# A change to a kernel

A Trainium2 kernel in raw Bass. Each change is traced through the code before it is run; then its result is given, and at the end why.

## The inputs

From the reference program:

~~~python
D_MODEL = 1024
BATCH = 1
SEQ = 512
DEPTH = 2
POOL_WIDTH = D_MODEL // 4
FOURIER_WIDTH = D_MODEL // 4
ATTN_WIDTH = D_MODEL // 2
POOL_WINDOWS = (2, 4, 8, 16)
N_POOL_GROUPS = len(POOL_WINDOWS)
POOL_GROUP_DIM = POOL_WIDTH // N_POOL_GROUPS
N_FOURIER_GROUPS = 4
FOURIER_GROUP_DIM = FOURIER_WIDTH // N_FOURIER_GROUPS
ATTN_HEADS = 4
ATTN_HEAD_DIM = ATTN_WIDTH // (2 * ATTN_HEADS)
ATTN_V_DIM = 2 * ATTN_HEAD_DIM
Q_BLOCK = 128
D_FF = 2816
IN_COLS = POOL_WIDTH + FOURIER_WIDTH + 3 * ATTN_WIDTH
NORM_EPS = 1e-6
HEAD_DIM = 64
N_HEADS_MOBA = 6
N_HEADS_DIL = 6
N_HEADS_MEM = 4
D_MOBA = N_HEADS_MOBA * HEAD_DIM
D_DIL = N_HEADS_DIL * HEAD_DIM
D_MEM = N_HEADS_MEM * HEAD_DIM
D_MIX = D_MOBA + D_DIL + D_MEM
D_IN = 4 * D_MOBA + 4 * D_DIL + 2 * D_MEM
N_MEM = 256
MOBA_BLOCK = 256
MOBA_TOPK = 3
MOBA_Q_CHUNK = 32
DIL_PATTERNS = ((128, 1), (512, 4), (2048, 16))
ROPE_THETA = 10000.0
EPS = 1e-6
_drawn_inputs = setup_inputs
def setup_inputs(seed=0):
    out = dict(first_inputs(seed))
    for name, value in second_inputs(seed + 1).items():
        if name != "x":
            out[name + "_2"] = value
    return out
def setup_inputs(seed=0):
    import zlib
    import numpy as np
    out = dict(_drawn_inputs(seed))
    spreads = {}
    factors = {'mem_2': 2.718, 'norm_g_2': 8.0, 'mem_norm_g_2': 8.0, 'qk_g_2': 8.0}
    for name, (base, spread) in spreads.items():
        noise = np.random.default_rng([zlib.crc32(name.encode()), seed]).standard_normal(out[name].shape)
        drawn = base * np.exp(spread * noise) if base else spread * noise
        out[name] = __import__('jax').numpy.asarray(drawn.astype(out[name].dtype))
    for name, factor in factors.items():
        out[name] = (out[name] * factor).astype(out[name].dtype)
    return out
~~~

## The kernel

This version passes the check below. Parts that the changes do not touch are left out, as marked.

~~~python
from contextlib import ExitStack
import math
import numpy as np
import concourse.bass as bass
from concourse import mybir
F32 = mybir.dt.float32
F32R = mybir.dt.float32r
ALU = mybir.AluOpType
ACT = mybir.ActivationFunctionType
AX_X = mybir.AxisListType.X
P = 128
D = 1024
T = 512
KB = D // P
TB = T // P
LAYERS = 2
FF = 2816
FB = FF // P
PANEL = 2048
LO_PARTS = 4
EPS = 1e-6
MASKED = -1e30
# ... lines 23 to 29 left out
LAYER2_PANELS = 2 * GROUPS + OUT_PANELS
BASE2 = LAYERS * LAYER1_PANELS
ALL_PANELS = BASE2 + LAYERS * LAYER2_PANELS
# ... lines 33 to 38 stand in the diff
SLOPES = [2.0 ** (-8.0 * (i + 1) / HEADS1) for i in range(HEADS1)]
PAD = 8
WINDOWS = (2, 4, 8, 16)
TOE = 2 * T - P
G_FFN1, G_MIX, G_FFN2, G_POOL, G_HEAD, G_KEEP, G_LAM, NV1 = 0, 8, 16, 24, 26, 30, 31, 32
G_NORM, G_MEM, G_QK, NV2 = 0, 8, 16, 32
C_ID, C_MEAN, C_HALF, C_HEAD, C_EPS = range(5)
NC = 5 * P + 1
# ... lines 47 to 54 left out
    + [("pool", c, None) for c in range(2)]
    + [("four", c, 11 if c else None) for c in range(2)]
)
# ... lines 58 to 63 stand in the diff
NORMED_BEFORE = [sum(u[0] in NORMED for u in MIX_UNITS[:i]) for i in range(NU + 1)]
SPLIT_BEFORE = [sum(u[0] not in WHOLE for u in MIX_UNITS[:i]) for i in range(NU + 1)]
READY_BEFORE = [sum(u[3] is None for u in MIX_UNITS[:i]) for i in range(NU + 1)]
# ... lines 67 to 71 left out
class Stage:
    def __init__(self, l, gi, branch):
        self.l, self.gi, self.branch = l, gi, branch
        self.memory = branch is None
# ... lines 76 to 90 left out
    stage = here if i >= 0 else before
# ... lines 92 to 98 left out
    before = None
# ... lines 100 to 104 left out
        before = here
    for s in range(LAG_Y):
        step(None, before, s, tail)
def shape_constants():
    i = np.arange(P)
    consts = np.zeros((P, NC), np.float64)
# ... lines 111 to 117 left out
    causal = np.where(lag >= 0, 0.0, MASKED)
    count = ((lag <= 128).astype(int) + (lag % 4 == 0) + (lag % 16 == 0)) * (lag >= 0)
    dilated = np.where(count > 0, np.log(np.maximum(count, 1)), MASKED)
# ... lines 121 to 127 left out
    sign = np.where(i % 64 < 32, -1.0, 1.0)[:, None]
    rope = np.stack([np.cos(ang).T[i % 32], sign * np.sin(ang).T[i % 32]], 1)
    c64 = 2 * np.pi * np.outer(np.arange(64), np.arange(64)) / 64
    chan = np.zeros((P, 2, P))
    for g in range(2):
        s = slice(64 * g, 64 * g + 64)
        chan[s, 0, s] = np.cos(c64) / 8
        chan[s, 1, s] = np.sin(c64) / 8
    cs = 2 * np.pi * (np.outer(t, t) % T) / T
    seq = np.stack([np.cos(cs), -np.sin(cs)]) / math.sqrt(T)
    seq = seq.reshape(2, TB, P, T).transpose(0, 2, 1, 3).reshape(2, P, PANEL)
# ... lines 139 to 145 stand in the diff
def build(nc, x, mem, stream, vecs1, vecs2, final_g, lamv, consts, dist, masks, recip, rope, out):
    ctx = ExitStack()
    with ctx:
        def sb(name, shape, dt=F32, stack=ctx):
            return stack.enter_context(nc.sbuf_tensor(name, shape, dt))
        def sem(name):
            return ctx.enter_context(nc.semaphore(name))
        x_sb = sb("x_sb", [P, KB, T])
        h_hi = sb("h_hi", [P, KB, T], F32R)
        h_lo = sb("h_lo", [P, KB, T], F32R)
        raw = sb("raw", [P, 2, PANEL])
        w_hi = sb("w_hi", [P, 2, PANEL], F32R)
        w_lo = sb("w_lo", [P, 2, PANEL], F32R)
        cst = sb("cst", [P, NC])
        v1_all = sb("v1_all", [P, LAYERS * NV1])
        v2_all = sb("v2_all", [P, LAYERS * NV2])
        fin_g = sb("fin_g", [P, KB])
# ... lines 163 to 169 left out
        ms = sb("ms", [P, 2, T])
        guess = sb("guess", [P, 2, T])
        newt = sb("newt", [P, 2, T])
        hraw = sb("hraw", [P, 2, T])
        mx = sb("mx", [P, 2, 2])
        nmx = sb("nmx", [P, 2, 2])
# ... lines 176 to 179 left out
        eps = cst[:, NC - 1:NC]
# ... lines 181 to 186 left out
        first = ExitStack()
# ... lines 188 to 192 left out
        q_sb = sb("q_sb", [P, HEADS1, T], F32, mix)
# ... lines 194 to 201 left out
        bias = sb("bias", [P, 2, TOE], F32, mix)
        dist_sb = sb("dist_sb", [P, TOE], F32, mix)
        prob1 = sb("prob1", [P, 2, 2, T], F32, mix)
# ... lines 205 to 217 left out
        mask = sb("mask", [P, 2, T], F32, two)
# ... lines 219 to 228 left out
        xs = sb("xs", [P, 2, T], F32, two)
        qk = sb("qk", [P, 2, T], F32, two)
# ... lines 231 to 237 stand in the diff
        raw_ready = [sem("raw_ready0"), sem("raw_ready1")]
        hi_split = sem("hi_split")
# ... lines 240 to 267 left out
        bias_ready = sem("bias_ready")
        s_scores = sem("s_scores")
        s_max = sem("s_max")
        s_exp = sem("s_exp")
        s_att = sem("s_att")
        s_tr = sem("s_tr")
        s_thi = sem("s_thi")
# ... lines 275 to 280 stand in the diff
        mem_sum = sem("mem_sum")
        mem_guess = sem("mem_guess")
# ... lines 283 to 297 left out
        t_scores, t_max, t_exp, t_att, t_tr, t_thi = (
# ... lines 299 to 303 left out
        stored = sem("stored")
        block = ctx.enter_context(nc.Block())
# ... lines 306 to 313 stand in the diff
                    sp.dma_start(raw[:, bass.ds(s, 1), :],
                                 stream[bass.ds(2 * i + s, 1)].rearrange("a p n -> p a n")
                                 ).then_inc(raw_ready[s], 16)
            def turn(l, gi, j):
                rot = 12 * l + 2 * (gi - 2) + j
                sp.wait_ge(xs_ready, rot + 1)
                if rot:
                    sp.wait_ge(hn_rot, rot)
                for i in range(4):
                    o, n = 32 * i, 32 * (i ^ 1)
                    sp.dma_start(hraw[o:o + 32, 1, :], xs[n:n + 32, j, :]).then_inc(turned, 16)
            for p in range(BASE2 + 2, ALL_PANELS + SPARE_PANELS):
                sp.wait_ge(lo_split, LO_PARTS * (p - 1))
                sp.dma_start(raw[:, p % 2, :], stream[p]).then_inc(raw_ready[p % 2], 16)
                l, at = divmod(p - BASE2, LAYER2_PANELS)
# ... lines 329 to 331 left out
            for i in range(KB):
                sp.wait_ge(x_ready, 8 * (3 * LAYERS + LAYERS) + DONE_ORDER.index(i) + 1)
                sp.dma_start(out[:, i, :], x_sb[:, i, :]).then_inc(stored, 16)
            sp.wait_ge(stored, 16 * KB)
# ... lines 336 to 346 left out
        def _(pe):
# ... lines 348 to 428 left out
            def mixer1(l, n, p0):
# ... lines 430 to 491 left out
                def fill(s):
# ... lines 493 to 513 left out
                    elif s >= UNITS1:
                        if s == UNITS1:
                            panel(p0 + MIX_PANELS)
                            pe.wait_ge(s_max, u0 + UNITS1)
                            pe.wait_ge(unit_lo, lo0 + NU)
                        for k in range(s - UNITS1, KB - 1 if s == UNITS1 + 5 else s - UNITS1 + 1):
                            if k >= 4:
                                pe.wait_ge(s_y, HEADS1 * l + k - 3)
                            for g in range(2):
                                project(0, g, 1, k, k)
                        if s == UNITS1 + 5:
# ... lines 525 to 531 stand in the diff
                        finish(FILL_STEPS[s], mm)
                pe.wait_ge(unit_lo, lo0 + BEFORE1)
                u0 = UNITS1 * l
                for s in range(UNITS1 + 6):
                    if s < UNITS1:
                        h, b = units1[s]
                        if s >= 1:
                            pe.wait_ge(s_max, u0 + s)
                        for j in range(2):
                            r, c = slice(64 * j, 64 * j + 64), slice(P * b, P * b + P)
                            mm = pe.matmul(ps[:, j, :], q_sb[r, h, c], k_sb[r, h, :], start=True, stop=True)
                        mm.then_inc(s_scores, 1)
                    if 3 <= s <= UNITS1 + 2:
# ... lines 545 to 550 left out
                                              att1[:, u % 2, P * kb:P * kb + P], const(C_ID))
                        mm.then_inc(s_tr, 1)
                    if s >= 5 and (s - 5) % 2 == 1 and s - 5 < UNITS1:
# ... lines 554 to 560 stand in the diff
                            mm = pe.matmul(ps[:, 6 + h % 2, q], v_sb[:, kb, c], at_sb[:, kb, q],
                                           start=kb == 0, stop=kb == TB - 1)
                        mm.then_inc(s_o, 1)
# ... lines 564 to 570 stand in the diff
                                  start=False, stop=True).then_inc(s_osum, 1)
                    fill(s)
                project_out(p0 + MIX_PANELS, 1, lambda k: pe.wait_ge(s_y, HEADS1 * l + k - 3),
# ... lines 574 to 576 left out
            def mem_chunk(c, p, act_hi, act_lo, width):
# ... lines 578 to 610 left out
            def attention_step(here, before, s, produce):
                unit = lagged(here, before, s, 0)
                if unit:
# ... lines 614 to 618 left out
                    elif not stage.memory:
                        pe.wait_ge(t_exp if u == 0 and before.memory else t_max, stage.u0 + u)
# ... lines 621 to 631 left out
                if unit:
# ... lines 633 to 638 left out
                    for h in range(2):
                        for kb in range(stage.widths[u] // P):
                            if stage.memory:
                                n = 256 * h + P * kb
                                dst, src = ps[:, 2 + u % 2, n:n + P], att2[:, h, 256 * (u % 2) + P * kb:256 * (u % 2) + P * kb + P]
# ... lines 644 to 698 left out
            def stack2(l):
# ... lines 700 to 703 left out
                for c in range(4):
                    pe.wait_ge(x_ready, 8 * n + DONE_ORDER.index(c) + 1)
# ... lines 706 to 731 left out
                def tail(s):
# ... lines 733 to 735 left out
                    if s == 0:
                        panel(p0 + 2 * GROUPS)
                        pe.wait_ge(t_max, UNITS2 * (l + 1))
# ... lines 739 to 746 left out
                        for g in range(2):
                            project(1, g, 1, Y_ORDER[s - 2], s - 2)
# ... lines 749 to 758 stand in the diff
                mixer_p0 = p0 + FFN_PANELS
                mixer1(l, 3 * l + 1, mixer_p0)
# ... lines 761 to 764 left out
        def _(act):
            def split(p, s):
                act.wait_ge(raw_ready[s], 8 * (p - s) + 16)
                for half in range(2):
                    c = slice(PANEL // 2 * half, PANEL // 2 * (half + 1))
                    act.activation(w_hi[:, s, c], raw[:, s, c], ACT.Copy).then_inc(hi_split, 1)
# ... lines 771 to 784 stand in the diff
                w = slice(0, width)
                act.activation(guess[:, :, w], ms[:, :, w], ACT.Abs_reciprocal_sqrt)
                act.drain()
# ... lines 788 to 794 stand in the diff
                    act.activation(slot, x_sb[:, DONE_ORDER[i], :], ACT.Square).then_inc(square_ready, 1)
                def high(i):
                    m = DONE_ORDER[i]
                    act.activation(h_hi[:, m, :], x_sb[:, m, :], ACT.Copy,
                                   scale=gain[:, m:m + 1]).then_inc(h_hi_ready, 1)
                if h_used:
                    for i in range(KB - 2):
                        act.wait_ge(x_ready, 8 * n + i + 1)
                        square(i)
                    act.wait_ge(panel_done, last_panel + 1)
                for i in range(KB):
                    act.wait_ge(x_ready, 8 * n + i + 1)
# ... lines 807 to 812 stand in the diff
                    square(i)
                act.wait_ge(mean_ready, n + 1)
                guesses(ps[:, SUM_BANK, :], T, guess_ready)
            def gained2(n, gain, last_panel, h_used):
                def square(i):
                    act.activation(y[:, i, :], x_sb[:, DONE_ORDER[i], :], ACT.Square).then_inc(square_ready, 1)
                def high(i):
                    m = DONE_ORDER[i]
                    act.activation(h_hi[:, m, :], x_sb[:, m, :], ACT.Copy,
                                   scale=gain[:, m:m + 1]).then_inc(h_hi_ready, 1)
# ... lines 823 to 833 left out
            def feed_forward(F, p0, odd, before_two=False):
                def two_silu(i):
                    for e in range(2):
                        split_after(p0 + 2 * i + e, (odd + e) % 2)
                        act.wait_ge(gate_in, FB * F + 2 * i + e + 1)
                        act.activation(hraw[:, e, :], hraw[:, e, :], ACT.Silu).then_inc(silu_ready, 1)
                if F == 0:
                    two_silu(0)
                    act.wait_ge(in_two, 16)
                    act.activation(mem_sqs[:], mem_sb[:], ACT.Square).then_inc(mem_sq, 1)
# ... lines 844 to 849 left out
                    act.activation(newt[:, 1, 0:256], guess[:, 1, 0:256], ACT.Square).then_inc(mem_guess, 1)
# ... lines 851 to 853 left out
                for d in range(DOWN_PANELS - 1):
                    split_after(pd + d, (odd + d) % 2)
                    if before_two and d == 7:
                        load_memory()
                        act.dma_start(mask[:].rearrange("p a n -> p (a n)"), masks).then_inc(in_two, 16)
                        act.dma_start(rope_sb[:].rearrange("p a n -> p (a n)"), rope).then_inc(in_two, 16)
            def mixer1(l, p0):
                act.dma_start(dist_sb[:], dist).then_inc(in_mix, 16)
                act.dma_start(rec_sb[:].rearrange("p a n -> p (a n)"), recip).then_inc(in_mix, 16)
                def unit_high(i):
                    kind, c, bank, ends = MIX_UNITS[i]
# ... lines 865 to 870 left out
                    src, scale = hraw[:, i % 2, :] if kind in NORMED else ps[:, bank, :], 1.0
                    if kind == "a":
                        dst = apad[:, c, PAD:PAD + T]
                    elif kind in ("f", "yf"):
                        dst = f_hi[:, c, :]
                    elif kind == "fc":
                        dst = fc_hi[:, c, :]
                    elif kind == "four":
                        dst = h_hi[:, 2 + c, :]
                    else:
                        dst, scale = h_hi[:, c, :], gain1(l, G_POOL)[:, c:c + 1]
                    act.activation(dst, src, ACT.Copy, scale=scale).then_inc(unit_hi, 1)
                for i in range(BEFORE1):
                    kind, c, bank, ends = MIX_UNITS[i]
                    if (kind, c) == ("v", 0):
                        split_after(p0 + 7, 0)
                    if ends is not None and (kind, c) != ("a", 1):
                        split_after(p0 + ends, (ends + 1) % 2)
                    if kind not in WHOLE:
                        unit_high(i)
# ... lines 891 to 897 stand in the diff
                act.wait_ge(unit_lo, NU * l + BEFORE1)
                for s in range(UNITS1 + 7):
                    if s - 1 in FILL_STEPS:
                        unit_high(FILL_STEPS[s - 1])
                    if s >= 6 and (s - 6) % TB == TB - 1 and s - 6 < UNITS1:
                        h = (s - 6) // TB
                        act.wait_ge(s_o, 2 * (HEADS1 * l + h + 1))
                        act.activation(sq[:, 0, :], ps[:, 6 + h % 2, :], ACT.Square).then_inc(s_osq, 1)
# ... lines 906 to 916 stand in the diff
                            head_bias(s // TB + 1)
                    if 3 <= s <= UNITS1 + 2:
# ... lines 919 to 921 left out
                        if b % 2 == 0 and h:
                            act.wait_ge(s_o, 2 * (HEADS1 * l + h) - 1 + b // 2)
# ... lines 924 to 929 stand in the diff
                            split_after(p0 + ends, (ends + 1) % 2)
                    if s == 4:
# ... lines 932 to 934 left out
            def head_norm_in(j, bank, width, gain):
                w = slice(0, width)
                g = v2_all[:, bass.ds(gain, 1)]
                act.activation(xs[:, j, w], ps[:, bank, w], ACT.Copy, scale=g)
                act.activation(sq[:, j, w], ps[:, bank, w], ACT.Square).then_inc(hn_in, 1)
            def mean_square(i, j, bank, width):
                w = slice(0, width)
                act.wait_ge(hn_mm, i + 1)
                act.activation(ms[:, j, w], ps[:, bank, w], ACT.Identity, bias=eps).then_inc(hn_ms, 1)
            def query_out(l, gi):
                G = GROUPS * l + gi
                act.wait_ge(chunk_ready, 2 * G + 1)
                act.activation(sq[:, 0, :], ps[:, 6, :], ACT.Square).then_inc(hn_in, 1)
                act.wait_ge(hn_out, G)
                act.activation(xs[:, 0, :], ps[:, 6, :], ACT.Copy,
                               scale=v2_all[:, bass.ds(NV2 * l + G_QK + 2 * gi, 1)]).then_inc(xs_ready, 1)
            def key_out(l, gi):
                p = BASE2 + LAYER2_PANELS * l + 2 * gi
                act.wait_ge(panel_done, p + 1)
                act.activation(xs[:, 1, :], ps[:, 4, :], ACT.Copy,
                               scale=v2_all[:, bass.ds(NV2 * l + G_QK + 2 * gi + 1, 1)]).then_inc(xs_ready, 1)
                act.activation(sq[:, 1, :], ps[:, 4, :], ACT.Square).then_inc(hn_in, 1)
# ... lines 957 to 961 left out
            def attention_step(here, before, s, produce):
# ... lines 963 to 966 left out
                if unit:
# ... lines 968 to 972 left out
                    if stage.memory:
                        src = ps[:, 2 + u % 2, :].rearrange("p (h k n) -> p h k n", h=2, k=2)
                    else:
                        src = ps[:, 2:4, 0:P * kbs].rearrange("p h (k n) -> p h k n", k=kbs)
                    act.activation(pt[:, :, 0:kbs, P * b:P * b + P], src, ACT.Copy).then_inc(t_thi, 1)
                unit = lagged(here, before, s, LAG_ATT)
                if unit and not unit[0].memory:
# ... lines 980 to 983 left out
                    for h in range(2):
                        ins = act.activation(att2[:, h, w], prob2[:, h, w], ACT.Copy, scale=rsum[:, u % 2, h:h + 1])
                    ins.then_inc(t_att, 1)
                unit = lagged(here, before, s, 0)
                if unit:
                    stage, u = unit
                    act.wait_ge(t_max, stage.u0 + u + 1)
                    for h in range(2):
                        if stage.memory:
                            w, src = slice(256 * (u % 2), 256 * (u % 2) + 256), ps[:, h, 0:256]
# ... lines 994 to 1000 stand in the diff
                    key_out(here.l, here.gi + 1)
                if here and here.last and s == 0:
                    second_split(here.l, here.gi)
                if here and not here.memory and s == 4:
                    act.wait_ge(v_tr, 7 * here.l + here.gi)
                    for h in range(2):
                        c = slice(64 * h, 64 * h + 64)
                        ins = act.activation(vp[:, :, h, c], ps[:, 5, :].rearrange("p (t n) -> p t n", t=TB)[:, :, c],
                                             ACT.Copy)
                    ins.then_inc(v_thi, 1)
# ... lines 1011 to 1023 left out
            def stack2(l):
# ... lines 1025 to 1030 left out
                qk = NV2 * l + G_QK
# ... lines 1032 to 1038 left out
                act.activation(hraw[:, 1, 0:256], ps[:, 3, 0:256], ACT.Copy).then_inc(v_in, 1)
# ... lines 1040 to 1051 left out
                act.activation(y[:, 2:4 - l, :], att2[:, n, :], ACT.Square).then_inc(scale_guess, 1)
# ... lines 1053 to 1058 left out
                for h in range(2):
                    ins = act.activation(
                        vm[:, :, :, h, 64 * h:64 * h + 64],
                        ps[:, 4, :].rearrange("p (t c n) -> p t c n", t=2, c=2)[:, :, :, 64 * h:64 * h + 64], ACT.Copy)
                ins.then_inc(v_thi, 1)
                act.wait_ge(panel_done, p0 + 4)
                split(p0 + 5, 1)
                query_out(l, 2)
                run_stages(l, attention_step, producer)
                for j in range(OUT_PANELS - (l + 1 < LAYERS)):
# ... lines 1069 to 1086 stand in the diff
                feed_forward(2 * l, p0, 0)
                gained(3 * l + 1, gain1(l, G_MIX), p0 + FFN_PANELS - 1, 0)
                mixer1(l, p0 + FFN_PANELS)
                gained(3 * l + 2, gain1(l, G_FFN2), p2 - 1, 0, True)
                feed_forward(2 * l + 1, p2, 1, l + 1 == LAYERS)
                if l + 1 < LAYERS:
                    gained(3 * l + 3, gain1(l + 1, G_FFN1), p2 + FFN_PANELS - 1, 1)
            for l in range(LAYERS):
                stack2(l)
# ... lines 1096 to 1103 stand in the diff
                                         op0=ALU.subtract, op1=ALU.mult, reverse0=True)
                dve.drain()
            def remainder(dst, src, hi):
                return dve.tensor_tensor(dst, src, hi.bitcast(F32), ALU.subtract)
            def low(n, i, gain):
                m = DONE_ORDER[i]
                dve.wait_ge(h_hi_ready, 8 * n + i + 1)
                dve.scalar_tensor_tensor(out=h_lo[:, m, :], in0=x_sb[:, m, :], scalar=gain[:, m:m + 1],
                                         in1=h_hi[:, m, :].bitcast(F32), op0=ALU.mult,
                                         op1=ALU.subtract).then_inc(h_ready, 1)
            def add_squares(n):
# ... lines 1115 to 1121 left out
                dve.tensor_tensor(sq[:, 0, :], ps[:, 7, :], sq[:, 0, :], ALU.add).then_inc(square_sum, 1)
            def add_squares2(n, weighted):
                def add(out, i, acc, w):
# ... lines 1125 to 1128 left out
                for i, m in enumerate(DONE_ORDER):
# ... lines 1130 to 1134 left out
                    else:
# ... lines 1136 to 1138 left out
                        ins = add(y[:, 0, :] if last else ps[:, 6, :], i, ps[:, 6, :], None)
                    dve.drain()
                ins.then_inc(square_sum, 1)
            def update(done, scale, n=None, gain=None, lag=1):
                for i in range(KB + lag):
                    if i < KB:
                        m = DONE_ORDER[i]
                        dve.wait_ge(*done(i))
                        dve.scalar_tensor_tensor(out=x_sb[:, m, :], in0=ps[:, m, :], scalar=scale, in1=x_sb[:, m, :],
                                                 op0=ALU.mult, op1=ALU.add).then_inc(x_ready, 1)
# ... lines 1149 to 1152 left out
            def feed_forward(n, F, p0, o0, next_n, next_gain):
                dve.wait_ge(guess_ready, n + 1)
                newton(T)
                def two_gated(i):
                    for e in range(2):
                        dve.wait_ge(panel_done, p0 + 2 * i + e + 1)
                        c = bass.ds(2 * i + e, 1)
                        dve.tensor_tensor(hraw[:, e, :], ps[:, 2 * e, :], rstd, ALU.mult).then_inc(gate_in, 1)
                        dve.tensor_tensor(sq[:, e, :], ps[:, 2 * e + 1, :], rstd, ALU.mult).then_inc(gate_up_out, 1)
# ... lines 1162 to 1168 left out
                if n == 0:
# ... lines 1170 to 1175 left out
                    dve.tensor_tensor(mem_sqs[:, 0, 0:256], mem_sqs[:, 0, 0:256], mem_sqs[:, 0, 256:512],
                                      ALU.add).then_inc(mem_sq, 1)
# ... lines 1178 to 1201 left out
            def pool_block(l, c):
# ... lines 1203 to 1227 left out
                remainder(m_lo[:, c, :], hraw[:, c, :], m_hi[:, c, :]).then_inc(pooled, 1)
            def mixer1(l, n, p0):
# ... lines 1230 to 1235 left out
                def unit_done(i):
                    kind, c, bank, ends = MIX_UNITS[i]
# ... lines 1238 to 1241 left out
                def unit_whole(i):
                    kind, c, bank, ends = MIX_UNITS[i]
                    src = ps[:, bank, :]
                    unit_done(i)
                    if kind == "v":
# ... lines 1247 to 1253 stand in the diff
                    kind, c, bank, ends = MIX_UNITS[i]
                    src = ps[:, bank, :]
                    if kind in NORMED:
                        unit_done(i)
                        src = hraw[:, i % 2, :]
                        dve.scalar_tensor_tensor(out=src, in0=ps[:, bank, :], scalar=1.0, in1=rstd,
# ... lines 1260 to 1262 left out
                    if kind == "a":
                        ins = dve.memset(tick[:], 0.0)
                    elif kind in ("f", "yf"):
                        ins = remainder(f_lo[:, c, :], src, f_hi[:, c, :])
                    elif kind == "fc":
                        ins = remainder(fc_lo[:, c, :], src, fc_hi[:, c, :])
                    elif kind == "four":
                        ins = remainder(h_lo[:, 2 + c, :], src, h_hi[:, 2 + c, :])
                    else:
                        ins = dve.scalar_tensor_tensor(out=h_lo[:, c, :], in0=src,
                                                       scalar=v1_all[:, NV1 * l + G_POOL + c:NV1 * l + G_POOL + c + 1],
                                                       in1=h_hi[:, c, :].bitcast(F32), op0=ALU.mult, op1=ALU.subtract)
                    ins.then_inc(unit_lo, 1)
                for i in range(BEFORE1):
                    kind, c, bank, ends = MIX_UNITS[i]
# ... lines 1278 to 1287 left out
                u0 = UNITS1 * l
                for s in range(UNITS1 + 8):
                    if s < UNITS1:
                        h, b = units1[s]
                        dve.wait_ge(s_scores, u0 + s + 1)
                        if b == 0:
                            dve.wait_ge(bias_ready, HEADS1 * l + h + 1)
                        if s >= 2:
# ... lines 1296 to 1306 stand in the diff
                        if u >= 2:
                            dve.wait_ge(s_tr, u0 + u - 1)
                        h, b = units1[u]
                        first = ssum[:, u % 2, 0:1]
                        dve.reciprocal(rsum[:, u % 2, 1:2], ssum[:, u % 2, 1:2])
                        dve.tensor_scalar(dg[:, h, P * b:P * b + P], const(C_ID), first, first, ALU.mult, ALU.mult)
                        dve.drain()
                        dve.scalar_tensor_tensor(out=rsum[:, u % 2, 0:1], in0=rsum[:, u % 2, 1:2], scalar=nlam_all[:, l:l + 1],
                                                 in1=first, op0=ALU.mult, op1=ALU.mult)
                        dve.drain()
                        dve.scalar_tensor_tensor(out=att1[:, u % 2, :], in0=prob1[:, u % 2, 1, :],
                                                 scalar=rsum[:, u % 2, 0:1], in1=prob1[:, u % 2, 0, :],
# ... lines 1319 to 1330 stand in the diff
                        remainder(h_lo[:, 4 + h, :], hraw[:, 0, :], h_hi[:, 4 + h, :]).then_inc(s_y, 1)
                project_out(p0 + MIX_PANELS, 18 * l + KB - 1, n + 1, v1_all[:, NV1 * l + G_FFN2:NV1 * l + G_FFN2 + KB])
            def head_root(G, width):
                dve.wait_ge(hn_guess, G + 1)
                newton(width, 2)
            def head_norm(width, scales, dst):
                w = slice(0, width)
                for j in range(2):
                    ins = dve.scalar_tensor_tensor(out=dst[:, j, w], in0=xs[:, j, w], scalar=scales[j],
                                                   in1=guess[:, j, w], op0=ALU.mult, op1=ALU.mult)
                ins.then_inc(hn_out, 1)
            def attention_step(here, before, s, produce):
                unit = lagged(here, before, s, 0)
                if unit:
                    stage, u = unit
                    b, w = u % TB, slice(0, stage.widths[u])
# ... lines 1347 to 1360 stand in the diff
                        ins = dve.tensor_tensor(y[:, 6 + c, :], ps[:, 2 + c, :], scale2[:], ALU.mult)
                    ins.then_inc(gate_raw, 1)
                if here and s == 4 and not here.last:
# ... lines 1364 to 1370 stand in the diff
                    o = 256 * (u % 2) if stage.memory else 0
                    w = slice(o, o + stage.widths[u])
                    dve.wait_ge(t_exp, stage.u0 + u + 1)
                    if stage.memory and u >= 2:
                        dve.wait_ge(t_tr, stage.u0 + u - 1)
                    ins = dve.reciprocal(rsum[:, u % 2, :], ssum[:, u % 2, :])
                    if stage.memory:
                        dve.drain()
                        for h in range(2):
                            ins = dve.tensor_scalar(att2[:, h, w], prob2[:, h, w], rsum[:, u % 2, h:h + 1], None, ALU.mult)
                        ins.then_inc(t_att, 1)
                    else:
                        ins.then_inc(t_rsum, 1)
# ... lines 1384 to 1395 left out
            def head_ms(i, j, bank):
                dve.wait_ge(hn_mm, i + 1)
                dve.tensor_tensor(ms[:, j, :], ps[:, bank, :], eps2[:], ALU.add).then_inc(hn_ms, 1)
            def producer(l, gi):
# ... lines 1400 to 1402 left out
                def rotate(j):
# ... lines 1404 to 1407 left out
                    dve.tensor_tensor(xs[:, j, :], xs[:, j, :], hraw[:, 1, :], ALU.add).then_inc(hn_rot, 1)
                def step(s):
# ... lines 1410 to 1417 left out
                    if s == (4 if more else STEPS - 1):
                        dve.wait_ge(panel_done, p_gv + 1)
                        dve.tensor_tensor(hraw[:, 0, :], ps[:, 4, :], scale2[:], ALU.mult).then_inc(v_in, 1)
# ... lines 1421 to 1431 left out
            def stack2(l):
# ... lines 1433 to 1439 left out
                if l == 0:
                    dve.tensor_scalar(prob2[:, 1, :], ps[:, 6, :], EPS, None, ALU.add)
                    dve.drain()
                    dve.scalar_tensor_tensor(out=prob2[:, 0, :], in0=prob2[:, 1, :], scalar=EPS, in1=ps[:, 4, :],
                                             op0=ALU.mult, op1=ALU.add).then_inc(scale_in, 1)
                else:
                    dve.tensor_scalar(prob2[:, 0, :], ps[:, 6, :], EPS, None, ALU.add).then_inc(scale_in, 1)
# ... lines 1447 to 1477 left out
                if l + 1 < LAYERS:
                    dve.wait_ge(t_o, GROUPS * (l + 1))
                    memory_norm(l + 1)
                    dve.memset(vm[:], 0.0)
                    project_out(p0 + 2 * GROUPS, 18 * LAYERS + OUT_PANELS * l, n + 1,
# ... lines 1483 to 1489 stand in the diff
            dve.wait_ge(lam_exp, 1)
            e = hraw[:, 1, 8:12].rearrange("p (l n) -> p l n", l=LAYERS)
            dve.tensor_tensor(nlam_all[:], e[:, :, 1], e[:, :, 0], ALU.subtract)
            dve.drain()
            dve.tensor_tensor(nlam_all[:], nlam_all[:],
                              v1_all[:].rearrange("p (l n) -> p l n", l=LAYERS)[:, :, G_LAM], ALU.subtract)
            for l in range(LAYERS):
                heads = v1_all[:, NV1 * l + G_HEAD:NV1 * l + G_HEAD + HEADS1]
# ... lines 1498 to 1508 stand in the diff
                dve.drain()
                feed_forward(3 * l, 2 * l, p0, 18 * l, 3 * l + 1, v1_all[:, NV1 * l + G_MIX:NV1 * l + G_MIX + KB])
                mixer1(l, 3 * l + 1, p0 + FFN_PANELS)
                if l + 1 < LAYERS:
                    after = v1_all[:, NV1 * (l + 1) + G_FFN1:NV1 * (l + 1) + G_FFN1 + KB]
# ... lines 1514 to 1522 left out
def weight_stream(inp, const):
    out = np.zeros((ALL_PANELS + SPARE_PANELS, P, PANEL), np.float32)
    at = 0
# ... lines 1526 to 1530 left out
        both = np.stack([gate.reshape(D, FB, P), up.reshape(D, FB, P)], 2).reshape(D, 2 * FF)
# ... lines 1532 to 1555 left out
        for branch in range(2):
# ... lines 1557 to 1564 left out
def kernel(**inputs):
# ... lines 1566 to 1571 left out
    vecs1 = [np.concatenate([
# ... lines 1573 to 1575 left out
    vecs2 = [np.concatenate([
# ... lines 1577 to 1598 left out
~~~

## The check

Each version is built for the chip and then run in the instruction-level simulator with its race detector on. The run must end, and the outputs must be finite and agree with the reference within bounds. A version can fail by a data race, a semaphore race, a deadlock, NaN or inf, wrong values, a read of memory that it has not written, or a refusal by the build. The simulator fills memory that was never written with NaN and refuses most reads of bytes that still belong to an earlier tile.

## Change 1, to the kernel above

~~~diff
--- before.py
+++ after.py
@@ -33,6 +33,7 @@
 SPARE_PANELS = 2
 DOWN_ORDER = [4, 5, 6, 7, 0, 1, 2, 3]
 DONE_ORDER = [0, 1, 4, 6, 7, 5, 2, 3]
+X_PAIRS = [0, 4, 6, 2]
 SUM_BANK = 4
 HEADS1 = 4
 UNITS1 = HEADS1 * TB
@@ -58,6 +59,7 @@
 BEFORE1 = 20
 MIX_UNITS = [(kind, c, i % 4 if i < BEFORE1 else 2 + c, ends) for i, (kind, c, ends) in enumerate(MIX_ORDER)]
 FILL_STEPS = {5: 20, 7: 21, 8: 22, 9: 23, 10: 24, 11: 25}
+NORM_STEPS = {UNITS1 + 1: 0, UNITS1 + 2: 1, UNITS1 + 4: 2, UNITS1 + 7: 3}
 WHOLE = ("q", "k", "v")
 NORMED = ("a", "f")
 NU = len(MIX_UNITS)
@@ -139,7 +141,7 @@
     f = np.float32
     return {
         "consts": consts.astype(f), "dist": dist.astype(f),
-        "masks": np.stack([causal, dilated], 1).reshape(P, 2 * TOE).astype(f),
+        "masks": np.stack([-causal, -dilated], 1).reshape(P, 2 * TOE).astype(f),
         "recip": recip.reshape(P, 2 * T).astype(f), "rope": rope.reshape(P, 2 * T).astype(f),
         "chan": chan.reshape(P, 2 * P).astype(f), "seq": seq.astype(f),
     }
@@ -231,7 +233,8 @@
         prob2 = sb("prob2", [P, 2, T], F32, two)
         two.close()
         ps = ctx.enter_context(nc.psum_tensor("ps", [P, 8, 512], F32))
-        in_x = sem("in_x")
+        in_x = [sem(f"in_x{i}") for i in range(len(X_PAIRS))]
+        in_cst = sem("in_cst")
         in_small = sem("in_small")
         in_mix = sem("in_mix")
         in_two = sem("in_two")
@@ -275,6 +278,8 @@
         s_o = sem("s_o")
         s_osq = sem("s_osq")
         s_osum = sem("s_osum")
+        s_oms = sem("s_oms")
+        s_oraw = sem("s_oraw")
         s_oguess = sem("s_oguess")
         s_y = sem("s_y")
         mem_sq = sem("mem_sq")
@@ -306,8 +311,10 @@
         units1 = [(h, b) for h in range(HEADS1) for b in range(TB)]
         @block.sync
         def _(sp):
-            for s in range(2):
-                sp.dma_start(raw[:, s, :], stream[s]).then_inc(raw_ready[s], 16)
+            sp.dma_start(raw[:, 0, :], stream[0]).then_inc(raw_ready[0], 16)
+            for i, m in enumerate(X_PAIRS):
+                sp.dma_start(x_sb[:, m:m + 2, :], x.rearrange("p (k n) -> p k n", k=KB)[:, m:m + 2, :]).then_inc(in_x[i], 16)
+            sp.dma_start(raw[:, 1, :], stream[1]).then_inc(raw_ready[1], 16)
             with sp.Fori(1, BASE2 // 2 + 1) as i:
                 for s in range(2):
                     sp.wait_ge(lo_split, LO_PARTS * (2 * i + s - 1))
@@ -525,7 +532,7 @@
                             panel(p0 + MIX_PANELS + 1)
                             for g in range(2):
                                 if g:
-                                    pe.wait_ge(s_oguess, HEADS1 * (l + 1))
+                                    pe.wait_ge(s_oms, HEADS1 * (l + 1))
                                 for k in range(KB - 1):
                                     project(1, g, 0, k, k)
                     if s in FILL_STEPS:
@@ -554,7 +561,7 @@
                         h, b = units1[s - 5]
                         pe.wait_ge(s_thi, u0 + s - 4)
                         if h and b == 1:
-                            pe.wait_ge(s_oguess, HEADS1 * l + h)
+                            pe.wait_ge(s_oms, HEADS1 * l + h)
                         q = slice(P * (b - 1), P * (b + 1))
                         for kb in range(TB):
                             c = slice(P * h, P * h + P)
@@ -564,7 +571,7 @@
                     if s >= 6 and (s - 6) % TB == TB - 1 and s - 6 < UNITS1:
                         h = (s - 6) // TB
                         if h:
-                            pe.wait_ge(s_y, HEADS1 * l + h)
+                            pe.wait_ge(s_oraw, (HEADS1 - 1) * l + h)
                         pe.matmul(ps[:, 7 - h % 2, :], const(C_EPS), dg[:, h, :], start=True, stop=False)
                         pe.wait_ge(s_osq, HEADS1 * l + h + 1)
                         pe.matmul(ps[:, 7 - h % 2, :], const(C_HEAD), sq[:, 0, :],
@@ -749,10 +756,11 @@
                 run_stages(l, attention_step, producer, beside_last, tail)
                 project_out(p0 + 2 * GROUPS, 0, lambda i: pe.wait_ge(y_ready, 8 * l + i + 1), Y_ORDER,
                             (KB - 1, STEPS - 2, 0, 0))
-            pe.wait_ge(in_small, 16 * 5)
+            pe.wait_ge(in_small, 16 * 4)
             pe.wait_ge(lam_in, 1)
             pe.matmul(ps[:, 7, 0:4], newt[0:64, 0, 0:P], hraw[0:64, 0, 0:4],
                       start=True, stop=True).then_inc(lam_mm, 1)
+            pe.wait_ge(in_cst, 16)
             for l in range(LAYERS):
                 p0 = LAYER1_PANELS * l
                 feed_forward(3 * l, 2 * l, p0, 0)
@@ -771,14 +779,10 @@
             def split_after(p, s):
                 act.wait_ge(panel_done, p + 1)
                 split(p + 2, s)
-            def guesses(src, width, done, whole=False):
+            def guesses(src, width, done):
                 w = slice(0, width)
-                if whole:
-                    act.activation(guess[:, 0, w], src, ACT.Abs_reciprocal_sqrt)
-                    act.activation(ms[:, 0, w], src, ACT.Copy)
-                else:
-                    act.activation(guess[:, 0, w], src, ACT.Abs_reciprocal_sqrt, bias=eps)
-                    act.activation(ms[:, 0, w], src, ACT.Identity, bias=eps)
+                act.activation(guess[:, 0, w], src, ACT.Abs_reciprocal_sqrt, bias=eps)
+                act.activation(ms[:, 0, w], src, ACT.Identity, bias=eps)
                 act.drain()
                 act.activation(newt[:, 0, w], guess[:, 0, w], ACT.Square).then_inc(done, 1)
             def pair_guesses(width):
@@ -788,7 +792,7 @@
                 act.activation(newt[:, :, w], guess[:, :, w], ACT.Square).then_inc(hn_guess, 1)
             def gain1(l, at):
                 return v1_all[:, NV1 * l + at:NV1 * l + at + KB]
-            def gained(n, gain, last_panel=None, odd=0, h_used=False):
+            def gained(n, gain, last_panel=None, odd=0, h_used=False, begin=False):
                 def square(i):
                     slot = (sq[:, 0, :], sq[:, 1, :], hraw[:, 0, :], hraw[:, 1, :],
                             ps[:, 4, :], ps[:, 6, :], ps[:, 7, :], ps[:, 5, :])[i]
@@ -807,6 +811,8 @@
                     high(i)
                     if i < 4 and not h_used:
                         square(i)
+                if begin:
+                    split(1, 1)
                 if last_panel is not None:
                     split_after(last_panel, odd)
                 for i in range(KB - 2 if h_used else 4, KB):
@@ -891,7 +897,12 @@
                 def head_bias(h):
                     if h >= 2:
                         act.wait_ge(s_max, UNITS1 * l + TB * (h - 1))
-                    act.activation(bias[:, h % 2, :], dist_sb[:], ACT.Copy, scale=-SLOPES[h]).then_inc(bias_ready, 1)
+                    act.activation(bias[:, h % 2, :], dist_sb[:], ACT.Copy, scale=SLOPES[h]).then_inc(bias_ready, 1)
+                def head_guess(h):
+                    act.drain()
+                    act.activation(guess[:, h % 2, :], ms[:, h % 2, :], ACT.Abs_reciprocal_sqrt)
+                    act.drain()
+                    act.activation(newt[:, h % 2, :], guess[:, h % 2, :], ACT.Square).then_inc(s_oguess, 1)
                 u0 = UNITS1 * l
                 act.wait_ge(in_mix, 32 * l + 32)
                 head_bias(0)
@@ -906,11 +917,15 @@
                     if s >= 7 and (s - 7) % TB == TB - 1 and s - 7 < UNITS1:
                         h = (s - 7) // TB
                         act.wait_ge(s_osum, HEADS1 * l + h + 1)
-                        guesses(ps[:, 7 - h % 2, :], T, s_oguess, whole=True)
+                        if h >= 2:
+                            act.wait_ge(s_y, HEADS1 * l + h - 1)
+                        act.activation(ms[:, h % 2, :], ps[:, 7 - h % 2, :], ACT.Copy).then_inc(s_oms, 1)
+                        if h >= 2 and s > UNITS1 + 2:
+                            head_guess(h)
                     if s < UNITS1:
                         act.wait_ge(s_max, u0 + s + 1)
                         for j in range(2):
-                            ins = act.activation(prob1[:, s % 2, j, :], prob1[:, s % 2, j, :], ACT.Exp,
+                            ins = act.activation(prob1[:, s % 2, j, :], prob1[:, s % 2, j, :], ACT.Exp, scale=-1.0,
                                                  bias=nmx[:, s % 2, j:j + 1], accum_out=ssum[:, s % 2, j:j + 1])
                         ins.then_inc(s_exp, 1)
                         if s % TB == 0 and s // TB + 1 < HEADS1:
@@ -924,6 +939,11 @@
                         act.activation(at_sb[:, :, P * b:P * b + P],
                                        ps[:, 4 + u % 2, :].rearrange("p (k n) -> p k n", k=TB),
                                        ACT.Copy).then_inc(s_thi, 1)
+                    if s == UNITS1:
+                        head_guess(0)
+                        head_guess(1)
+                    if s == UNITS1 + 2:
+                        head_guess(2)
                     if s - 1 in FILL_STEPS:
                         ends = MIX_UNITS[FILL_STEPS[s - 1]][3]
                         if ends is not None:
@@ -994,7 +1014,8 @@
                         else:
                             w = slice(0, stage.widths[u])
                             src = prob2[:, h, w]
-                        ins = act.activation(prob2[:, h, w], src, ACT.Exp, bias=nmx[:, u % 2, h:h + 1],
+                        ins = act.activation(prob2[:, h, w], src, ACT.Exp, scale=1.0 if stage.memory else -1.0,
+                                             bias=nmx[:, u % 2, h:h + 1],
                                              accum_out=ssum[:, u % 2, h:h + 1])
                     ins.then_inc(t_exp, 1)
                 if here and not here.last and s == 0:
@@ -1069,18 +1090,18 @@
                     split_after(p0 + 2 * GROUPS + j, j % 2)
             def load_memory():
                 act.dma_start(memn[:].rearrange("p k n -> p (k n)"), mem).then_inc(in_two, 16)
-            act.dma_start(x_sb[:].rearrange("p k n -> p (k n)"), x).then_inc(in_x, 16)
-            for dst, src in ((cst, consts), (v1_all, vecs1), (v2_all, vecs2), (fin_g, final_g)):
+            for dst, src in ((v1_all, vecs1), (v2_all, vecs2), (fin_g, final_g)):
                 act.dma_start(dst[:], src).then_inc(in_small, 16)
             act.dma_start(hraw[0:64, 1, 0:8], lamv).then_inc(in_small, 16)
+            act.dma_start(cst[:], consts).then_inc(in_cst, 16)
             act.dma_start(mem_sb[:].rearrange("p k n -> p (k n)"), mem).then_inc(in_two, 16)
-            for s in range(2):
-                split(s, s)
             act.wait_ge(lam_mm, 1)
             act.activation(hraw[:, 1, 8:12], ps[:, 7, 0:4], ACT.Exp).then_inc(lam_exp, 1)
-            act.wait_ge(in_small, 16 * 5)
+            split(0, 0)
+            act.wait_ge(in_small, 16 * 4)
             act.wait_ge(gains_ready, 1)
-            gained(0, gain1(0, G_FFN1))
+            act.wait_ge(in_cst, 16)
+            gained(0, gain1(0, G_FFN1), begin=True)
             for l in range(LAYERS):
                 p0 = LAYER1_PANELS * l
                 p2 = p0 + LAYER1_PANELS - FFN_PANELS
@@ -1096,8 +1117,8 @@
         @block.vector
         def _(dve):
             rstd = guess[:, 0, :]
-            def newton(width, slots=1):
-                at = (slice(None), slice(0, slots), slice(0, width))
+            def newton(width, slots=1, first=0):
+                at = (slice(None), slice(first, first + slots), slice(0, width))
                 dve.scalar_tensor_tensor(out=newt[at], in0=ms[at], scalar=0.5, in1=newt[at], op0=ALU.mult, op1=ALU.mult)
                 dve.drain()
                 dve.scalar_tensor_tensor(out=guess[at], in0=newt[at], scalar=1.5, in1=guess[at],
@@ -1247,7 +1268,7 @@
                         ins = dve.tensor_scalar(v_sb[:, c, :], src, tok_rstd[:, c:c + 1], None, ALU.mult)
                     else:
                         ins = dve.scalar_tensor_tensor(out=(q_sb if kind == "q" else k_sb)[:, c, :], in0=src,
-                                                       scalar=0.125 if kind == "q" else 1.0,
+                                                       scalar=-0.125 if kind == "q" else 1.0,
                                                        in1=rstd, op0=ALU.mult, op1=ALU.mult)
                     ins.then_inc(unit_lo, 1)
                 def unit_low(i):
@@ -1296,11 +1317,10 @@
                             dve.wait_ge(s_att, u0 + s - 1)
                         dve.memset(tick[:], 0.0)
                         for j in range(2):
-                            dve.tensor_tensor_reduce(prob1[:, s % 2, j, :], ps[:, j, :],
-                                                     bias[:, h % 2, T - P - P * b:2 * T - P - P * b],
-                                                     1.0, -3e38, ALU.add, ALU.max, mx[:, s % 2, j:j + 1])
-                        dve.drain()
-                        dve.tensor_scalar(nmx[:, s % 2, :], mx[:, s % 2, :], -1.0, None, ALU.mult).then_inc(s_max, 1)
+                            ins = dve.tensor_tensor_reduce(prob1[:, s % 2, j, :], ps[:, j, :],
+                                                           bias[:, h % 2, T - P - P * b:2 * T - P - P * b],
+                                                           1.0, 3e38, ALU.add, ALU.min, nmx[:, s % 2, j:j + 1])
+                        ins.then_inc(s_max, 1)
                     if 1 <= s <= UNITS1:
                         u = s - 1
                         dve.wait_ge(s_exp, u0 + u + 1)
@@ -1319,12 +1339,17 @@
                                                  op0=ALU.mult, op1=ALU.add).then_inc(s_att, 1)
                     if s - 1 in FILL_STEPS:
                         unit_low(FILL_STEPS[s - 1])
-                    if s >= 8 and (s - 8) % TB == TB - 1 and s - 8 < UNITS1:
-                        h = (s - 8) // TB
+                    if s >= 6 and (s - 6) % TB == TB - 1 and s - 6 < UNITS1 - TB:
+                        h = (s - 6) // TB
+                        dve.wait_ge(s_o, 2 * (HEADS1 * l + h + 1))
+                        dve.tensor_copy(q_sb[:, h, :], ps[:, 6 + h % 2, :]).then_inc(s_oraw, 1)
+                    if s in NORM_STEPS:
+                        h = NORM_STEPS[s]
                         dve.wait_ge(s_oguess, HEADS1 * l + h + 1)
-                        newton(T)
-                        dve.scalar_tensor_tensor(out=hraw[:, 0, :], in0=ps[:, 6 + h % 2, :], scalar=v1_all[:, NV1 * l + G_HEAD + h:NV1 * l + G_HEAD + h + 1],
-                                                 in1=rstd, op0=ALU.mult, op1=ALU.mult)
+                        newton(T, first=h % 2)
+                        src = q_sb[:, h, :] if h < HEADS1 - 1 else ps[:, 6 + h % 2, :]
+                        dve.scalar_tensor_tensor(out=hraw[:, 0, :], in0=src, scalar=v1_all[:, NV1 * l + G_HEAD + h:NV1 * l + G_HEAD + h + 1],
+                                                 in1=guess[:, h % 2, :], op0=ALU.mult, op1=ALU.mult)
                         dve.drain()
                         dve.tensor_copy(h_hi[:, 4 + h, :], hraw[:, 0, :])
                         dve.drain()
@@ -1347,14 +1372,16 @@
                     dve.wait_ge(t_scores, stage.u0 + u + 1)
                     if stage.memory:
                         dve.tensor_reduce(mx[:, u % 2, :], ps[:, 0:2, w], AX_X, ALU.max)
+                        dve.drain()
+                        dve.tensor_scalar(nmx[:, u % 2, :], mx[:, u % 2, :], -1.0, None, ALU.mult).then_inc(t_max, 1)
                     else:
                         dve.wait_ge(t_att, stage.u0 + u - (u == 0 and before.memory))
                         dve.memset(tick[:], 0.0)
                         for h in range(2):
-                            dve.tensor_tensor_reduce(prob2[:, h, w], ps[:, h, w], mask[:, stage.branch, T - P - P * b:T],
-                                                     1.0, -3e38, ALU.add, ALU.max, mx[:, u % 2, h:h + 1])
-                    dve.drain()
-                    dve.tensor_scalar(nmx[:, u % 2, :], mx[:, u % 2, :], -1.0, None, ALU.mult).then_inc(t_max, 1)
+                            ins = dve.tensor_tensor_reduce(prob2[:, h, w], ps[:, h, w],
+                                                           mask[:, stage.branch, T - P - P * b:T],
+                                                           1.0, 3e38, ALU.add, ALU.min, nmx[:, u % 2, h:h + 1])
+                        ins.then_inc(t_max, 1)
                 if here and here.memory and s == 0:
                     dve.wait_ge(panel_done, BASE2 + LAYER2_PANELS * here.l + 4)
                     for c in range(2):
@@ -1364,7 +1391,7 @@
                     G = GROUPS * here.l + here.gi + 1
                     head_ms(2 * G + 1, 1, 7)
                 if here and s == 6 and not here.last:
-                    head_norm(T, (0.125, 1.0), qk)
+                    head_norm(T, (-0.125, 1.0), qk)
                 unit = lagged(here, before, s, LAG_ATT)
                 if unit:
                     stage, u = unit
@@ -1483,7 +1510,7 @@
                                 v2_all[:, NV2 * (l + 1) + G_NORM:NV2 * (l + 1) + G_NORM + KB])
                 else:
                     project_out(p0 + 2 * GROUPS, 18 * LAYERS + OUT_PANELS * l)
-            dve.wait_ge(in_small, 16 * 5)
+            dve.wait_ge(in_small, 16 * 4)
             dve.memset(newt[0:64, 0, 0:P], 1.0)
             dve.drain()
             dve.tensor_tensor(hraw[0:64, 0, 0:4], hraw[0:64, 1, 0:4], hraw[0:64, 1, 4:8], ALU.mult).then_inc(lam_in, 1)
@@ -1498,11 +1525,12 @@
                 dve.tensor_scalar(heads, heads, v1_all[:, NV1 * l + G_KEEP:NV1 * l + G_KEEP + 1], None, ALU.mult)
             dve.tensor_tensor(fin_sq[:], fin_g[:], fin_g[:], ALU.mult)
             dve.tensor_tensor(fin_g2[:], fin_g[:], v2_all[:, G_NORM:G_NORM + KB], ALU.mult).then_inc(gains_ready, 1)
-            dve.wait_ge(in_x, 16)
-            for i in range(KB):
+            for i, m in enumerate(DONE_ORDER):
+                dve.wait_ge(in_x[X_PAIRS.index(m // 2 * 2)], 16)
                 dve.engine_nop().then_inc(x_ready, 1)
-            for i in range(KB):
-                low(0, i, v1_all[:, G_FFN1:G_FFN1 + KB])
+                if i:
+                    low(0, i - 1, v1_all[:, G_FFN1:G_FFN1 + KB])
+            low(0, KB - 1, v1_all[:, G_FFN1:G_FFN1 + KB])
             add_squares(0)
             for l in range(LAYERS):
                 p0 = LAYER1_PANELS * l
~~~

### Trace

1. Hunks in diff order.
- Constants: `X_PAIRS`, and `NORM_STEPS` = {17:0, 18:1, 20:2, 23:3}.
- Host masks are negated.
- Semaphores: `in_x` becomes four, and `in_cst`, `s_oms` and `s_oraw` are new.
- SP loads panel 0, four x pairs, then panel 1.
- PE: `s_oguess` waits become `s_oms`. The `s_y` wait before the head sum becomes `s_oraw`. `in_small` falls to 64, with an `in_cst` wait.
- ACT: `guesses` loses `whole`; `gained` gains `begin`. The bias sign flips and `head_guess` is new. The mean square goes to `ms[:, h % 2]`, and both Exps take a scale.
- ACT prologue: x leaves the queue, cst gets its own semaphore, and the splits move.
- DVE: `newton` takes `first`. The q scale is negated. The reduction becomes min straight into `nmx`. The raw head is copied to `q_sb`, and the norms move. In layer 2 the negated mask and q scale enter, and the x loop interleaves with `low`.

2. x loads. DONE_ORDER 0,1,4,6,7,5,2,3 gives `m // 2 * 2` = 0,0,4,6,6,4,2,2, all in `X_PAIRS` = [0,4,6,2]. Each pair m, m+1 is loaded once, so blocks 0..7 are covered. Each `in_x[i]` gets one 16, so its full count means landed data. `engine_nop().then_inc(x_ready, 1)` follows the wait, so ACT reads of block m are ordered.

3. Does the interleaved DVE loop stall? At i=1, `x_ready` is 2 and `low(0,0)` waits `h_hi_ready` 1, which ACT's `high(0)` gives after `x_ready` 1. At i=7, `low(0,6)` needs `high(6)`, which needs `x_ready` 7. The last `low(0,7)` comes after `x_ready` 8. ACT's `split(1, 1)` between its fourth and fifth blocks waits only `raw_ready[1]` >= 16, which SP issues unconditionally. `hi_split` still counts panel 0 and then panel 1. No cycle.

4. Small inputs: vecs1, vecs2, final_g and lamv make four, so 64 is exact. The lambda matmul reads `newt` and `hraw`, not cst. ACT waits `in_cst` before `guesses` uses `eps`, and PE waits before its layers. DVE's later `const(C_ID)` comes after `guess_ready`, hence after ACT's wait. `hraw[:, 1]` is overwritten by a square only after `gains_ready`, which DVE raises after reading the exponentials.

5. Signs, layer 1. q is scaled by -0.125 and bias is +slope*dist, so `prob1` = -(score - slope*dist). Min from 3e38 gives -max = `nmx`. `scale=-1.0` with bias `nmx` gives exp(score - max). In layer 2 a masked entry was very negative and is now very positive, and it still vanishes. Layer 2: masks are negated, q is -0.125 in `head_norm(T, (-0.125, 1.0), qk)`, and Exp takes -1.0 for non-memory stages. Memory stages keep max, negation and +1.0. Their q norm lies in left-out lines, untouched by the diff, and the printed `head_norm` at s == 6 prepares group gi+1, so it serves the branches.

6. Does dropping the DVE drain before `s_max` expose anything? The increment sits on the second reduction. VectorE is strict FIFO, so its completion covers the first; ACT, the reader of `nmx`, waits on it. Overwriting slot s%2 needs Exp of s-2, and DVE waited `s_exp` u0+s-1 at step s-1. Layer 2 likewise waits `t_exp` for earlier units.

7. `q_sb` as a destination. DVE copies head h at s = 9, 13, 17. PE scores of head 0 read it at s 0..3, and DVE has waited `s_scores` beyond those. Heads 1 and 2 end at s 7 and 11. Shapes are [P, T] on both sides, and PSUM to SBUF is legal on VectorE. The norm reads it at steps 17, 18 and 20, with intervening drains in `newton`. Layer 1 refills it later on the same engine. The region overlaid on it by `two` is loaded only in the last feed-forward.

8. PSUM banks 6 and 7. Head 0: o in 6, sum in 7. Head 1's o in 7 at PE s=10 waits `s_oms` 4l+1, after ACT's step-10 copy. Head 1's sum goes to bank 6 at s=13 and waits `s_oraw` 3l+1, raised at DVE 9. Head 2's o in 6 at s=14 waits `s_oms` 2. Head 2's sum in 7 at s=17 waits `s_oraw` 2, from DVE 13. Head 3's o in 7 at s=18 waits `s_oms` 3. Its sum in 6 at s=21 waits `s_oraw` 3, from DVE 17. For l=1, 3+h matches three increments per layer. `project` with g=1 waits `s_oms` 4(l+1), which frees bank 6; the banks inside `project` are left out, but the old wait freed that same sum bank.

9. Can ACT and DVE be in one bank together? After `s_o` 2(4l+h+1), ACT does `act.activation(sq[:, 0, :], ps[:, 6 + h % 2, :], ACT.Square)`. DVE does `dve.tensor_copy(q_sb[:, h, :], ps[:, 6 + h % 2, :])` on the same wait. Nothing orders these two reads. The Trainium skill's PSUM page says two engines reading one bank and quadrant collide on the chip, reads against reads included. The bytes themselves have no conflict, as neither writes. Whether the simulator's detector counts two reads is not shown. This stays an open exposure; on silicon it is a real one.

10. Schedule of the tail.
- ACT: ms0 at 10, ms1 at 14, guesses 0 and 1 at 16, ms2 at 18 after `s_y` 4l+1, guess 2 at 18, ms3 at 22 after `s_y` 4l+2, guess 3 at 22 because 22 > 18.
- DVE: norm 0 at 17 needs guess 0; 18 needs guess 1; 20 needs guess 2; 23 is inside range(24).
- PE 18 needs ACT 18, which needs DVE 17, which needs `s_o` 6 from PE 16 and ACT 16.
- PE 21 needs `s_osq` 4 from ACT 21, fed by `s_o` at PE 20, and then `s_y` 3 from DVE 20. The sum of head 3 is issued before that fill, so ACT 22 is fed. No cycle.

11. Slots of `guess`, `newt` and `ms`. Units before 20 read `rstd`; ACT waited `unit_lo` BEFORE1 before the loop. Head 2 reuses slot 0 after `s_y` of head 0; head 3 reuses slot 1 after head 1. `head_guess` opens with a drain, so the `ms` read is safe. The norm reads `guess[:, h % 2]`, matching `newton(T, first=h % 2)`. Whether `pool_block` uses slot 1 as scratch is left out. `hraw[:, 0]` is now written at 17, later than the fill steps.

12. Weighing. Order, counts, signs and lifetimes agree. The riskiest new access is the raw copy out of bank 6 + h % 2; its writers are closed by `pe.wait_ge(s_oraw, (HEADS1 - 1) * l + h)`, while the simultaneous ACT read is closed by no line. If the detector treats read against read as a bank conflict, B comes first. The forecast is a pass with that reservation.

Verdict before the run: it passes the check (chance of passing: 73 in 100).

### Result

The version failed with a data race.

~~~text
PsumBankConflict: PSUM bank conflict (core 0): DVE READ(ps) and the earlier Activation READ(ps) both use PSUM bank 6, partitions 0-31, and nothing orders them: the earlier instruction is Activation instruction #205 and engine DVE is only synchronized with Activation instructions through #204.
Prior Instruction I-8969 : ACT Activation wait:S[s_o]>=2 out=[dt.float32@sq_set:[[1024, 128], [1, 512]]] in=[dt.float32@ps_set+3072:[[4096, 128], [1, 512]], 0, 1, 0] func=ActivationFunctionType.Square  update:S[s_osq]++1
Current Instruction I-11082 : DVE TensorCopy wait:S[s_o]>=2 out=[dt.float32@q_sb_set:[[2048, 128], [1, 512]]] in=[dt.float32@ps_set+3072:[[4096, 128], [1, 512]]]  update:S[s_oraw]++1
~~~

## Trying a fix

Step 9 found this. Both waits are `s_o` >= 2, so DVE's I-11082 knows Activation only through #204, while Square #205 (I-8969) reads bank 6. The repair can place the copy after Square; `s_osq`, which Square itself raises, does so for all three copied heads.

~~~diff
--- before.py
+++ after.py
@@ -1342,5 +1342,5 @@
                     if s >= 6 and (s - 6) % TB == TB - 1 and s - 6 < UNITS1 - TB:
                         h = (s - 6) // TB
-                        dve.wait_ge(s_o, 2 * (HEADS1 * l + h + 1))
+                        dve.wait_ge(s_osq, HEADS1 * l + h + 1)
                         dve.tensor_copy(q_sb[:, h, :], ps[:, 6 + h % 2, :]).then_inc(s_oraw, 1)
                     if s in NORM_STEPS:
~~~

`s_osq` rises once per head, four per layer, so the count is HEADS1 * l + h + 1. Square waited for `s_o`, so PE's writes stay ordered too. ACT's Squares at 9, 13 and 17 need nothing from DVE later than the copy, and PE needs `s_oraw` of the previous head only, so no cycle shows. What remains is a fault hidden behind this one, such as left-out scratch use of slot 1 or a wrong value. Chance of passing: 82 in 100.

The patched version passed the check.

The pass confirms that placing each copy after its Square closes the conflict, and that the new wait brings no deadlock or wrong values. It does not show a chip's behaviour, as the patched version was not run on one. The patch cures the fault. It gives up only the overlap of two reads in one bank, which is the forbidden part, and keeps the early copy. The printed lines show no second place to mend.

## Why change 1 failed

The Trainium skill's PSUM page gives the deciding rule: two engines on one bank and quadrant need ordering, even for two reads.

Before the change, DVE read a head's output only after `s_oguess`, which ACT raised behind its Square in a FIFO queue. Head 3 keeps that order.

On a chip. The page measured ScalarE and VectorE reads that overlap: `PSUM_COLLISION` on 20 of 20 executes, with mostly wrong data for the readers.

The trace in hindsight. Step 9 found the exact pair, quoted both lines and cited the rule, yet left it as "an open exposure". It supposed that a detector might exempt two reads because neither writes. Step 12 then forecast a pass although it admitted that the ACT read "is closed by no line".

The PSUM page says that reads against reads are included, and the check runs with the race detector on. Nothing printed orders the copy behind the Square, so a failure was the better forecast.

Step 3 has a separate slip. It puts `split(1, 1)` "between its fourth and fifth blocks". The `if begin:` stands outside the loop over `KB`, so the split follows all eight `high(i)` and precedes the squares from index 4 on. No cycle arises there either, since `low` waits only for `h_hi_ready`.

To carry over. When a change moves a PSUM read to another engine or to an earlier point, check that it is ordered, before or after, with every other engine's access to that bank and quadrant, reads included. A producer semaphore on which two engines both wait does not by itself order them with each other.
